# A change to a kernel

A Trainium2 kernel in raw Bass. Each change is traced through the code before it is run; then its result is given, and at the end why.

## The inputs

From the reference program:

~~~python
D_MODEL = 1024
BATCH = 1
SEQ = 512
DEPTH = 2
DEC_BATCH = 8
DEC_SEQ = 4
PAST_LEN = 4096
PAGE_SIZE = 128
MIX_WIDTH = D_MODEL
H_GLA = 4
DV_GLA = (MIX_WIDTH // 2) // H_GLA
DK_GLA = DV_GLA // 2
GATE_RANK = 16
GATE_TEMP = 16.0
H_RET = 4
DK_RET = (MIX_WIDTH // 2) // H_RET
DV_RET = DK_RET
D_FF = ((8 * D_MODEL // 3 + 127) // 128) * 128
CHUNK = 64
ROPE_BASE = 10000.0
EPS = 1e-6
PROJ_SIZES = (H_GLA * DK_GLA, H_GLA * DK_GLA, H_GLA * DV_GLA, H_GLA * DV_GLA, GATE_RANK,
              H_RET * DK_RET, H_RET * DK_RET, H_RET * DV_RET, H_RET * DV_RET)
PROJ_COLS = sum(PROJ_SIZES)
kernel_name = "hymba_gla_retnet_macaron_step"
_drawn_inputs = setup_inputs
def setup_inputs(seed: int = 0) -> dict:
    key = jax.random.key(seed)
    ks = jax.random.split(key, 16)
    f = jnp.float32
    nrm = lambda k, shape, s: jax.random.normal(k, shape, f) * s
    return {
        "x_prompt": nrm(ks[0], (BATCH, SEQ, D_MODEL), 1.0),
        "x_sample": nrm(ks[1], (DEC_BATCH, DEC_SEQ, D_MODEL), 1.0),
        "state_gla": nrm(ks[2], (DEPTH, DEC_BATCH, H_GLA, DK_GLA, DV_GLA), 2.0),
        "state_ret": nrm(ks[3], (DEPTH, DEC_BATCH, H_RET, DK_RET, DV_RET), 2.0),
        "norm_g": 1.0 + nrm(ks[4], (DEPTH, 6, D_MODEL), 0.05),
        "w1_gu": nrm(ks[5], (DEPTH, D_MODEL, 2 * D_FF), D_MODEL ** -0.5),
        "w1_down": nrm(ks[6], (DEPTH, D_FF, D_MODEL), D_FF ** -0.5),
        "w2_gu": nrm(ks[7], (DEPTH, D_MODEL, 2 * D_FF), D_MODEL ** -0.5),
        "w2_down": nrm(ks[8], (DEPTH, D_FF, D_MODEL), D_FF ** -0.5),
        "w_in": nrm(ks[9], (DEPTH, D_MODEL, PROJ_COLS), D_MODEL ** -0.5),
        "w_a2": nrm(ks[10], (DEPTH, GATE_RANK, H_GLA * DK_GLA), GATE_RANK ** -0.5),
        "b_a": nrm(ks[11], (DEPTH, H_GLA * DK_GLA), 0.1),
        "gn_gla": 1.0 + nrm(ks[12], (DEPTH, H_GLA * DV_GLA), 0.05),
        "gn_ret": 1.0 + nrm(ks[13], (DEPTH, H_RET * DV_RET), 0.05),
        "w_out": nrm(ks[14], (DEPTH, MIX_WIDTH, D_MODEL), MIX_WIDTH ** -0.5),
    }
def setup_inputs(seed=0):
    import zlib
    import numpy as np
    out = dict(_drawn_inputs(seed))
    spreads = {}
    factors = {}
    for name, (base, spread) in spreads.items():
        noise = np.random.default_rng([zlib.crc32(name.encode()), seed]).standard_normal(out[name].shape)
        drawn = base * np.exp(spread * noise) if base else spread * noise
        out[name] = __import__('jax').numpy.asarray(drawn.astype(out[name].dtype))
    for name, factor in factors.items():
        out[name] = (out[name] * factor).astype(out[name].dtype)
    return out
~~~

## The kernel

This version passes the check below. Parts that the changes do not touch are left out, as marked.

~~~python
from contextlib import ExitStack
import concourse.bass as bass
from concourse import mybir
F32 = mybir.dt.float32
F32R = mybir.dt.float32r
U8 = mybir.dt.uint8
ALU = mybir.AluOpType
ACT = mybir.ActivationFunctionType
AX = mybir.AxisListType
P = 128
EPS = 1e-6
LN_EXP = "natural_log_exp_and_others"
GATE_TEMP = 16.0
SPLIT_SLOTS = 4
UNITS = 4
UNIT_KT = 8
CH = 128
LEVELS = (64, 32, 16, 8, 4, 2, 1)
PLAIN_GROUPS = 3
TERM_INPUTS = (4, 5, 6, 0, 1, 2, 3)
C_ORDER = ("c11", "u2", "u3", "u4_c22", "c12", "c21")
class Signal:
    def __init__(self, sem, per_layer):
        self.sem, self.per = sem, per_layer
    def at(self, l, i):
        return l * self.per + (i + 1)
def const_layout(HR, T, TS, NS):
    cols, at = {}, 0
# ... lines 29 to 31 left out
        cols[name] = (at, at + n)
        at += n
    return cols, at
def trunk_kernel(nc, x_prompt, x_sample, state_gla, state_ret, norm_g, w1_gu, w1_down, w2_gu, w2_down,
                 w_in, w_a2, b_a, gn_gla, gn_ret, w_out, consts, masks,
                 y_prompt, y_sample, gla_p, ret_p, gla_s, ret_s, gammas):
    DEPTH, NS, HG, DKG, DV = state_gla.shape
    HR, DKR = state_ret.shape[2:4]
    TP, D = x_prompt.shape[1:]
    DS = x_sample.shape[1]
    TS = NS * DS
    T = TP + TS
    HALF = T // 2
    TA = 2 * CH
    TOK = (slice(0, TA), slice(TA, T))
    KD = D // P
    KP = KD // 2
    FF = w1_down.shape[1]
    KF = FF // P
    GR = w_a2.shape[1]
    NCH = TP // CH
    HA = HG + HR
    QT = HG * DKG // P
# ... lines 55 to 60 stand in the diff
    V_GLA = DEPTH * NN * KD
    V_RET = V_GLA + DEPTH * HG
    V_BA = V_RET + DEPTH * HR
# ... lines 64 to 74 left out
    DOWN_GROUPS, OUT_GROUPS = KD, KD // UNITS
    UP = (0, PLAIN_GROUPS + DOWN_GROUPS + len(IN_GROUPS) + OUT_GROUPS)
    DOWN = (UP[0] + PLAIN_GROUPS, UP[1] + PLAIN_GROUPS)
    WIN = DOWN[0] + DOWN_GROUPS
    WOUT = WIN + len(IN_GROUPS)
    GROUPS = DOWN[1] + DOWN_GROUPS
    NL = len(LEVELS)
    TILE0 = 2 * PLAIN_GROUPS
    NPAIR = KF - TILE0
    TH = T // 2
    KH = KD // 2
    NTERM = len(TERM_INPUTS)
    FIRST_HIGH = 4
    LATE = (NTERM - FIRST_HIGH) * KH
# ... lines 89 to 112 left out
    STATS_AT, SUMS_AT = (2, 2, 4), 3
# ... lines 114 to 119 left out
    with ExitStack() as ctx:
        def sb(name, shape, dt=F32):
            return ctx.enter_context(nc.sbuf_tensor(name, shape, dt))
        def sem(name):
            return ctx.enter_context(nc.semaphore(name))
        def sig(name, per_layer):
            return Signal(sem(name), per_layer)
        def overlay(*tensors):
            out = []
            with ExitStack() as place:
                for name, shape, dt in tensors:
                    out.append(place.enter_context(nc.sbuf_tensor(name, shape, dt)))
            return out
        x = sb("x", [P, KD, T])
        raw = sb("raw", [P, UNITS, UNIT_KT, P])
        w_hi = sb("w_hi", [P, SPLIT_SLOTS, UNIT_KT // 2, P], F32R)
        w_lo = sb("w_lo", [P, SPLIT_SLOTS, UNIT_KT // 2, P], F32R)
# ... lines 137 to 144 stand in the diff
        sq = sb("sq", [P, 2, T])
        tmp = sb("tmp", [P, 2, T])
# ... lines 147 to 152 stand in the diff
        xs_hi, xs_lo = overlay(("xs_hi", [P, KD, T], F32R), ("xs_lo", [P, KD, T], F32R))
        y, = overlay(("y", [P, KD, T], F32))
        _, held = overlay(("ahead_of_held", [P, KD * T], F32), ("held", [P, HELD, 2, P], F32R))
        ret_state, gla_state, v_gla_s, v_split, k_split = overlay(
            ("ret_state", [P, HR, NS, DV], F32), ("gla_state", [P, QT, NS, DV], F32),
            ("v_gla_s", [TS, HG, P], F32), ("v_split", [P, HA, P], F32R),
            ("k_split", [P, HR * P + QT * P], F32R))
# ... lines 160 to 165 stand in the diff
        _, t_2 = overlay(("ahead_of_t_2", [P, (LATE + TILE0) * T], F32), ("t_2", [P, KH, TH], F32))
        _, xn = overlay(("ahead_of_xn", [P, (KF + 9) * T], F32), ("xn", [P, 4, KH, TH], F32))
        _, first_t1 = overlay(("ahead_of_first_t1", [P, (KF + 17) * T], F32), ("first_t1", [P, 2, KH, TH], F32R))
        _, first_t3_hi = overlay(("ahead_of_first_t3", [P, (KF - 2) * T], F32), ("first_t3_hi", [P, KH, TH], F32R))
        _, first_t3_lo = overlay(("ahead_of_first_t3_lo", [P, (KF + 9) * T], F32), ("first_t3_lo", [P, KH, TH], F32R))
# ... lines 171 to 192 left out
        _, y_out, o_lo, o_hi = overlay(("ahead_of_v_t", [P, 7 * QT * T + QT * HALF], F32), ("y_out", [P, KD, T], F32),
                                       ("o_lo", [P, HA, T], F32R), ("o_hi", [P, HA, T], F32R))
        assert KD == HA == 2 * HR
        _, x_sq = overlay(("ahead_of_g_t", [P, (7 * QT + HA) * T + QT * HALF], F32), ("x_sq", [P, KD, T], F32))
        _, q_lvl = overlay(("ahead_of_g_t2", [P, (7 * QT + HA) * T + QT * HALF], F32), ("q_lvl", [P, QT, HALF], F32))
        _, w_third = overlay(("ahead_of_a_gla", [P, (7 * QT + 2 * HA + 2 * HR) * T + QT * HALF], F32),
                             ("w_third", [P, UNIT_KT, 2, P], F32R))
        _, w_fourth = overlay(("ahead_of_fourth", [P, 7 * QT * T + QT * HALF - 2 * UNIT_KT * P], F32),
# ... lines 201 to 207 left out
        ps = ctx.enter_context(nc.psum_tensor("ps", [P, 8, 512], F32))
        ps_row = ps.rearrange("p b c -> p (b c)")
        def pair(i):
            at = 2 * i * 512 + 512 - TA
# ... lines 212 to 217 stand in the diff
        def c(name, parts=P):
            a, b = cc[name]
# ... lines 220 to 225 stand in the diff
        cos, sin = c("cos"), c("sin")
        def gain(l, n, k):
            return vecs[:, bass.ds(l * (NN * KD) + (n * KD + k), 1)]
        def post_gain(l, q, k):
            return vecs[:, bass.ds(l * (NN * KD) + ((2 * q + 1) * KD + k), 1)]
# ... lines 231 to 234 left out
        raw_ready = [sem(f"raw_ready{i}") for i in range(UNITS)]
# ... lines 236 to 238 left out
        split_used = [sem(f"split_used{i}") for i in range(SPLIT_SLOTS)]
# ... lines 240 to 248 left out
        Y_AT = (0, KD + 1, 2 * KD + 3)
        y_sq, y_read = sig("y_sq", 3 * KD + 4), sig("y_read", 3 * KD + 4)
# ... lines 251 to 258 left out
        pair_loaded = [sem(f"pair_loaded{u}") for u in range(UNITS)]
        sum_ready, term_high, term_done = sig("sum_ready", 2 * NPAIR * 4), sig("term_high", 2 * NPAIR * NTERM), sig("term_done", 2 * NPAIR * NTERM)
        outer_ready, inner_ready = sig("outer_ready", 2 * (3 * NPAIR - 1)), sig("inner_ready", 2 * (4 * NPAIR + 1))
        t1_moved, t3_moved = sig("t1_moved", 2 * 2), sig("t3_moved", 2 * 2)
        kept_ready, c_ready = sig("kept_ready", 2 * NPAIR), sig("c_ready", 2 * NPAIR * len(C_ORDER))
# ... lines 264 to 269 stand in the diff
        swapped, rot_parts, rotated = sig("swapped", 2 * HR), sig("rot_parts", 2 * HR), sig("rotated", 2 * HR)
        silu_done = sig("silu_done", HA)
# ... lines 272 to 297 left out
        def wait(eng, signal, l, i):
            eng.wait_ge(signal.sem, signal.at(l, i))
        def split_slot(u, half):
            return 2 * (u % 2) + half
        def half_units(kt):
            return (0, 0, (kt + 1) // 2), (1, (kt + 1) // 2, kt // 2)
        UNIT_ORDER = tuple((u, half) for u in range(UNITS) for half in range(2))
        PAIR_ORDER = ((0, 0), (1, 0), (0, 1), (1, 1)) + UNIT_ORDER[4:]
        def wait_unit(eng, g, u):
            eng.wait_ge(split_used[split_slot(u, 1)], 2 * g + (u // 2 + 2))
# ... lines 308 to 322 left out
        def wait_done(eng, l, f, n, j):
            wait(eng, term_done, l, (f * NPAIR + n) * NTERM + j)
# ... lines 325 to 331 left out
        def wait_c(eng, l, f, n, which):
            wait(eng, c_ready, l, (f * NPAIR + n) * len(C_ORDER) + C_ORDER.index(which))
        def wait_slot(eng, l, f, n, j):
            if n:
                wait_done(eng, l, f, n - 1, j)
            elif j < SPLIT_SLOTS:
                eng.wait_ge(split_used[j], 2 * plain_end(l, f) + 1)
            elif (l, f) != (0, 0):
                wait_done(eng, l, f - 1, NPAIR - 1, j)
# ... lines 341 to 351 left out
        def xb_part(c_, part, n):
            if c_ == 0 and n < T1_MOVE + 1 + part:
                return first_t1[:, part]
# ... lines 355 to 360 stand in the diff
            wait_unit(eng, l * GROUPS + (WIN + (t - 1) // UNITS), (t - 1) % UNITS)
        def y_buf(q):
            return y_out if q == 1 else y
        held_ends = [sum(DOWN_KT[:u + 1]) * 2 * P for u in HELD_UNITS]
        needs = [min(n for n, end in enumerate(held_ends) if end >= min((k + 1) * T, held_ends[-1])) for k in range(KD)]
# ... lines 366 to 373 left out
        def weight_place(u, half, k0, n, keep, own=None):
            if own is not None:
                return own[:, k0:k0 + n, 0, :], own[:, k0:k0 + n, 1, :]
            if keep:
                at = sum(DOWN_KT[:u]) + k0
# ... lines 379 to 390 left out
        def _(sp):
            sp.dma_start(cst[:, :], consts[:, 0:TAB0]).then_inc(loaded, 16)
            for c_ in range(NCH // 2):
                sp.dma_start(x_tok[:, c_, :], x_prompt[0, c_ * P:(c_ + 1) * P, :]).then_inc(x_loaded[c_], 16)
            def unit(g, u, rows, kt):
                sp.wait_ge(split_ready[split_slot(u, 1)], 2 * g + (u // 2 + 1))
                sp.sem_inc(units_issued, 1)
                sp.dma_start(raw[:, u, 0:kt, :], rows.rearrange("(k p) m -> p k m", p=P)).then_inc(raw_ready[u], 16)
            def k_parts(g, w, l, cols, kts):
                k0 = 0
                for u in range(UNITS):
                    unit(g, u, w[l, k0 * P:(k0 + kts[u]) * P, cols], kts[u])
                    k0 += kts[u]
            def load_next(l, f, n, e, w_gu, w_down):
                u = 2 * (n % 2) + e
                if n < 2:
                    sp.wait_ge(split_ready[split_slot(u, 1)], 2 * plain_end(l, f) + (u // 2 + 1))
                elif e == 0:
                    wait_sum(sp, l, f, n - 2, SUM_ORDER[min(n - 2, 2)][3])
                    wait_term(sp, l, f, n - 2, 1)
                else:
                    wait_term(sp, l, f, n - 2, 6)
                if n < NPAIR:
                    col = (TILE0 + n) * P + e * FF
# ... lines 415 to 423 stand in the diff
                sp.dma_start(h_away[2 * l + f, :, t - AWAY0, :], low_away[:, :].bitcast(F32)).then_inc(sent_away, 16)
            def fetch(l, f, part):
                wait_done(sp, l, f, NPAIR - 1, part)
                t0, t1 = AWAY0 + part * KH, min(AWAY0 + (part + 1) * KH, AWAY1)
# ... lines 428 to 433 stand in the diff
                        unit(l * GROUPS + UP[f] + i, u, w_gu[l, :, bass.ds(i * (2 * P) + (u // 2 * P + u % 2 * FF), P)], KD)
                for n in range(2):
                    for e in range(2):
                        load_next(l, f, n, e, w_gu, w_down)
                load_next(l, f, 2, 0, w_gu, w_down)
                for n in range(NPAIR):
                    load_next(l, f, n + 2, 1, w_gu, w_down)
                    if AWAY0 <= TILE0 + n - 1 < AWAY1:
# ... lines 442 to 456 stand in the diff
                    for u in range(UNITS):
                        unit(l * GROUPS + (WIN + j), u, w_in[l, :, col + u * P:col + (u + 1) * P], KD)
                for j in range(OUT_GROUPS):
                    for u in range(UNITS):
                        unit(l * GROUPS + (WOUT + j), u, w_out[l, :, j * (UNITS * P) + u * P:j * (UNITS * P) + (u + 1) * P], KD)
                    if j == 0:
                        sp.wait_ge(in_read.sem, l * NIN + NIN)
# ... lines 464 to 471 left out
            sp.wait_ge(y_copied, 4)
            sp.dma_start(y_rows[:, 0:2, :], y_tok[:, 0:2, :]).then_inc(stored, 16)
            sp.wait_ge(y_copied, 6)
            sp.dma_start(y_rows[:, 2:4, 0:W], y_tok[:, 2:4, 0:W]).then_inc(stored, 16)
            sp.wait_ge(y_copied_dve, 2)
            sp.dma_start(y_rows[:, 2:4, W:2 * W], y_tok[:, 2:4, W:2 * W]).then_inc(stored, 16)
# ... lines 478 to 482 left out
        def _(pool):
# ... lines 484 to 486 left out
            def group(g, kts, order=UNIT_ORDER, keep=(), own={}):
                for i, (u, half) in enumerate(order):
                    _, k0, n = half_units(kts[u])[half]
                    hi, lo = weight_place(u, half, k0, n, u in keep, own.get(u))
                    pool.wait_ge(hi_split, g * (2 * UNITS) + (i + 1))
                    pool.tensor_tensor(lo, raw[:, u, k0:k0 + n, :], hi.bitcast(F32), ALU.subtract)\
                        .then_inc(split_ready[split_slot(u, half)], 1)
# ... lines 494 to 499 left out
            def mask_queries(l):
# ... lines 501 to 507 left out
                for n, src, dst in ((QT, q_dec, q_gla_s), (HR, q_r, q_ret_s)):
                    for b0, nb in ((0, NS - 1), (NS - 1, 1)):
                        t0, at, step_ = TP + b0 * DS, b0 * (TS + DS), (TS + DS if nb > 1 else DS)
# ... lines 511 to 520 left out
            for l in range(DEPTH):
                for f in range(2):
# ... lines 523 to 525 left out
                    for n, j in POOL_LOWS:
                        if j == 6 and n + 1 < NPAIR:
                            wait_sum(pool, l, f, n + 1, 1)
                        elif j == 6:
                            wait(pool, h_ready, l, f * KF + TILE0 + n - 1)
# ... lines 531 to 538 stand in the diff
                        pool.tensor_tensor(a_w[:, :, GR:2 * GR], a_raw[:, :, :], a_w[:, :, 0:GR].bitcast(F32),
                                           ALU.subtract).then_inc(a_split.sem, 1)
                        group(l * GROUPS + WIN, FULL_KT, own=THIRD_OWN)
                        with pool.Fori(1, len(IN_GROUPS)) as i:
                            group(l * GROUPS + WIN + i, FULL_KT)
# ... lines 544 to 548 left out
        def _(pe):
            for s in range(SPLIT_SLOTS):
                pe.sem_inc(split_used[s], 1)
            def wait_split(g, u, half):
                pe.wait_ge(split_ready[split_slot(u, half)], 2 * g + (u // 2 + 3))
# ... lines 554 to 559 left out
            def unit(g, u, kt, hi, lo, k0, bank, first, last, before_k=None, halves=(0, 1), turn=0):
                for half, h0, n in half_units(kt):
                    if half not in halves:
                        continue
                    s = split_slot(u, half)
                    wait_split(g, u, half)
                    for k in range(n):
                        if before_k:
                            before_k(k0 + h0 + k)
                        mm = products(w_hi[:, s, k, :], w_lo[:, s, k, :], hi, lo, k0 + h0 + k, bank, first and h0 + k == 0,
                                      last and h0 + k == kt - 1, turn=turn)
                    mm.then_inc(split_used[s], 1)
# ... lines 572 to 650 left out
            def ffn(l, f):
                g0 = l * GROUPS + UP[f]
# ... lines 653 to 657 left out
                unit(g0, 3, KD, xs_hi, xs_lo, 0, 6, True, True,
                     before_k=lambda k: pre_stats(l, 2 * f) if k == SUMS_AT else None)
                for i in range(1, PLAIN_GROUPS):
                    for par in range(2):
                        wait(pe, up_scaled, l, f * TILE0 + 2 * i + par - 2)
# ... lines 663 to 665 left out
                wait_c(pe, l, f, NPAIR - 1, "u4_c22")
                def wait_h(k):
                    if not AWAY0 <= k < AWAY1:
                        wait(pe, h_ready, l, f * KF + k)
                    elif (k - AWAY0) % KH == 0:
                        pe.wait_ge(fetched[(k - AWAY0) // KH], 16 * (2 * l + f + 1))
                def down_tile(m, par, before_k=None):
                    k0 = 0
                    for u in range(UNITS):
# ... lines 675 to 690 stand in the diff
                for a, order in ((0, (0, 1, 2, 3)), (1, (3, 0, 1, 2))):
                    for u in order:
                        for half, h0, n in half_units(DOWN_KT[u]):
                            s = split_slot(u, half)
# ... lines 695 to 697 left out
                            for k in range(n):
                                kx = starts[u] + h0 + k
                                mm = products(wh[:, k, :], wl[:, k, :], h_hi, h_lo, kx, 2, u == order[0] and h0 + k == 0,
                                              u == order[-1] and h0 + k == DOWN_KT[u] - 1, parts=(a,), turn=LATE)
                                if k == n - 1 and a == (0 if u in HELD_UNITS else 1):
                                    mm.then_inc(split_used[s], 1)
# ... lines 704 to 742 left out
            def level_scores(l, n):
# ... lines 744 to 749 left out
                for c_ in range(NCH):
                    for hh in range(QT):
                        at = (c_ * QT + hh) * (CH // 2)
# ... lines 753 to 1046 left out
        def _(act):
# ... lines 1048 to 1060 left out
            def split_high(g, u, kts, halves_of=(0, 1), keep=False, own=None):
                for half in halves_of:
                    if half == 0:
                        act.wait_ge(raw_ready[u], g * 16 + 16)
                    _, k0, n = half_units(kts[u])[half]
                    if not keep and own is None:
                        act.wait_ge(split_used[split_slot(u, half)], 2 * g + (u // 2 + 1))
                    hi, _ = weight_place(u, half, k0, n, keep, own)
                    act.activation(hi, raw[:, u, k0:k0 + n, :], ACT.Copy).then_inc(hi_split, 1)
# ... lines 1070 to 1124 left out
            def xb_split(l, f, c_):
                if c_ in (4, 5):
                    wait(act, xn_ready, l, f * KD + (KH - 1 if c_ == 4 else KD - 1))
                else:
                    if c_ != 2:
                        wait(act, t_ready, l, f * 4 + {6: 2, 0: 1, 1: 3, 3: 4}[c_] - 1)
                    if c_ in (2, 3):
                        act.wait_ge(split_used[SPLIT_SLOTS - 1], 2 * plain_end(l, f) + 1)
                act.activation(xb_part(c_, 0, 0), xb_source(c_), ACT.Copy).then_inc(xb_high.sem, 1)
            def move_part(l, f, n):
                if n in (T3_MOVE, T3_MOVE + 1):
                    act.wait_ge(xb_ready.sem, xb_ready.at(l, f * NTERM + 4))
                    act.activation(xb[:, 1, n - T3_MOVE], xb_part(1, n - T3_MOVE, 0), ACT.Copy).then_inc(t3_moved.sem, 1)
                elif n in (T1_MOVE, T1_MOVE + 1):
                    act.wait_ge(xb_ready.sem, xb_ready.at(l, f * NTERM + 3))
                    act.activation(xb[:, 0, n - T1_MOVE], xb_part(0, n - T1_MOVE, 0), ACT.Copy).then_inc(t1_moved.sem, 1)
            def keep(l, f, n):
# ... lines 1142 to 1146 left out
                act.activation(kept, ps[:, 0, 0:TH], ACT.Copy).then_inc(kept_ready.sem, 1)
            def silu_pair(l, f, n):
                wait_c(act, l, f, n, "c12")
                act.activation(tmp[:, 0, :], tmp[:, 0, :], ACT.Silu).then_inc(pair_silu.sem, 1)
            def pair_high(l, f, n):
                wait(act, h_made, l, f * NPAIR + n)
# ... lines 1153 to 1159 stand in the diff
                    term_split(l, f, n, 6)
                    pair_high(l, f, n - 1)
# ... lines 1162 to 1177 left out
            def up(l, f):
# ... lines 1179 to 1196 left out
                    term_split(l, f, 0, j)
                for n in range(NPAIR):
# ... lines 1199 to 1205 stand in the diff
                g = first_group(l + q // 2, (q + 1) % 3)
                for u, half in units:
                    split_high(g, u, FULL_KT, (half,))
            def split_before(l, q, g0, m):
# ... lines 1210 to 1214 left out
            def split_behind(l, q, g0, m):
                if q != 1:
                    split_high(g0 + m + 1, 1, DOWN_KT, (1,), keep=(m + 2 == KD))
                    split_high(g0 + m + 1, 2, DOWN_KT, keep=(m + 2 == KD))
                    split_high(g0 + m + 1, 3, DOWN_KT)
                elif m + 2 < KD - 1:
                    split_high(g0 + (m + 2) // UNITS, (m + 2) % UNITS, FULL_KT, own=w_third if m + 2 == KD - 2 else None)
# ... lines 1222 to 1242 stand in the diff
                        after_tile(l, m)
                if q == 1:
                    first_units(l, q, UNIT_ORDER[0:2])
                    wait(act, out_part_done, l, 0)
                    evict(l, q, KD - 2, TOK[0])
# ... lines 1248 to 1266 left out
                last = q == 2 and l == DEPTH - 1
# ... lines 1268 to 1446 left out
        def _(dve):
# ... lines 1448 to 1616 left out
            def up(l, f):
# ... lines 1618 to 1650 left out
                for n in range(NPAIR):
                    pair_window(l, f, n)
# ... lines 1653 to 1658 stand in the diff
                wait(dve, y_sq, l, Y_AT[q] + m)
                if m > 1:
                    wait(dve, acc_step, l, q * (KD - 2) + m - 2)
                cols = TOK[0] if q == 1 and m == KD - 2 else slice(0, T)
                dve.tensor_tensor(acc[:, cols], sq[:, 0, :] if m == 1 else acc[:, cols], sq[:, m % 2, cols], ALU.add)\
                   .then_inc(acc_step.sem, 1)
            def residual(l, q, pre=None):
# ... lines 1666 to 1668 left out
                for a in range(2):
# ... lines 1670 to 1675 left out
                    def add_y(j):
                        wait(dve, y_scaled, l, (2 * q + a) * KP + j)
                        xj = x[:, 2 * j:2 * j + 2, TOK[a]]
                        dve.tensor_tensor(xj, xj, y_buf(q)[:, 2 * j:2 * j + 2, TOK[a]], ALU.add).then_inc(x_ready.sem, 1)
# ... lines 1680 to 1706 left out
            def rotate(l, n):
                buf, scale = (q_r, 1.0) if n < HR else (k_r, DKR ** -0.5)
# ... lines 1709 to 1909 left out
            def update_sample_state(l, i):
# ... lines 1911 to 1913 left out
                if h < HG:
                    rows, q = slice(h % 2 * DKG, (h % 2 + 1) * DKG), h // 2
# ... lines 1916 to 1961 left out
                    o = dve.tensor_copy(cst[i * TS:(i + 1) * TS, cc[name][0]:cc[name][1]], c(name, TS))
            o.then_inc(tables_spread, 1)
# ... lines 1964 to 1971 stand in the diff
                        wait(dve, pre_ready, l, 1)
                        dve.wait_ge(tables_loaded, 16 * l + 16)
# ... lines 1974 to 2045 left out
                for m in range(KD):
                    add_squares(l, 1, m)
                    for i in DELTAS_BEHIND.get(m, ()) if m > 1 else ():
                        update_sample_state(l, i)
                        if i + 2 < HA:
# ... lines 2051 to 2058 stand in the diff
                dve.tensor_copy(y_tok[:, c_, W:2 * W], ps[:, 2 * c_ + 1, :]).then_inc(y_copied_dve, 1)
            dve.wait_ge(y_turned, 5)
            dve.tensor_copy(y_tok[0:TS, NCH, W:2 * W], ps[0:TS, 2, :]).then_inc(y_copied_dve, 1)
# ... lines 2062 to 2065 left out
def _tables(np, HR, DKR, TP, NS, DS):
    TS = NS * DS
    T = TP + TS
    cols, n = const_layout(HR, T, TS, NS)
# ... lines 2070 to 2075 left out
    half = DKR // 2
# ... lines 2077 to 2104 left out
def kernel(**inputs):
# ... lines 2106 to 2112 left out
    DEPTH, NS, HG, DKG, DV = given["state_gla"].shape
    HR, DKR = given["state_ret"].shape[2:4]
    B, TP, D = given["x_prompt"].shape
    DS = given["x_sample"].shape[1]
# ... lines 2117 to 2127 left out
~~~

## The check

Each version is built for the chip and then run in the instruction-level simulator with its race detector on. The run must end, and the outputs must be finite and agree with the reference within bounds. A version can fail by a data race, a semaphore race, a deadlock, NaN or inf, wrong values, a read of memory that it has not written, or a refusal by the build. The simulator fills memory that was never written with NaN and refuses most reads of bytes that still belong to an earlier tile. The race detector takes semaphore waits and drains, with what follows from them, as order. Queue order serves between TensorE's matmuls and transposes, except in the row-tile case below; on another engine it does not order a compute instruction's write after an earlier compute instruction's read, whatever the distance. It also counts as data races, when nothing orders them, two engines on one PSUM bank and 32-partition quadrant, reads included; two matmuls from different row tiles of one tiling mode into one bank and quadrant; and two Pool instructions in which different Q7 cores both read or both write the same 16 partitions, the cores being counted from each operand's start partition. A wait on an engine's compute instruction covers its earlier compute instructions. Most reads of SBUF or PSUM bytes last written under another tensor's name are refused, padding included.

## Change 1, to the kernel above

~~~diff
--- before.py
+++ after.py
@@ -55,6 +55,13 @@
     NN = norm_g.shape[1]
     DOWN_KT = [(KF + UNITS - 1 - u) // UNITS for u in range(UNITS)]
     FULL_KT = [KD] * UNITS
+    KPAIRS, ROW_PAIRS = 3, 3
+    BK = 2 * KPAIRS
+    BLOCK_KT = [(KF - BK) // UNITS] * UNITS
+    BLOCK_ROWS = 2 * ROW_PAIRS
+    DOWN_ORDER, DOWN_HIGHS = (0, 2, 3, 1, 5, 4, 6), (0, 1, 3, 2, 4, 5, 6)
+    DOWN_BANK, DOWN_SUM_BANK = {0: 4, 2: 5, 4: 6, 3: 7}, {1: 4, 2: 5, 3: 6, 4: 7}
+    BLOCK_BEHIND = (UNITS, 2, 2)
     HELD_UNITS = (0, 1, 2)
     HELD = sum(DOWN_KT[u] for u in HELD_UNITS)
     cc, _ = const_layout(HR, T, TS, NS)
@@ -137,8 +144,10 @@
         TAB0 = cc["cos"][0]
         cst = sb("cst", [P, TAB0])
         late_hi, late_lo = overlay(("late_hi", [P, 2, KH, P], F32R), ("late_lo", [P, 3, KH, P], F32R))
+        dt_last, down_u2 = overlay(("dt_last", [P, 2, 4, T // 2], F32R), ("down_u2", [P, T // 2], F32))
         tab = sb("tab", [P, consts.shape[1] - TAB0])
         msk = sb("msk", [P, masks.shape[1]], U8)
+        down_lo1, = overlay(("down_lo1", [P, KPAIRS, P], F32R))
         rstd_pre = sb("rstd_pre", [P, T])
         acc = sb("acc", [P, T])
         low_away, = overlay(("low_away", [P, T], F32R))
@@ -147,6 +156,7 @@
         vecs = sb("vecs", [P, NV])
         chunk_decay = sb("chunk_decay", [P, QT, NCH + NS])
         last_hi, = overlay(("last_hi", [P, KH, P], F32R))
+        down_hi5, down_lo0 = overlay(("down_hi5", [P, KPAIRS, P], F32R), ("down_lo0", [P, KPAIRS, P], F32R))
         s_gla = sb("s_gla", [P, 2, 2, QT, DV])
         a_raw = sb("a_raw", [P, KD, GR])
         a_w = sb("a_w", [P, KD, 2 * GR], F32R)
@@ -160,6 +170,8 @@
         _, v_spread, k_spread = overlay(
             ("ahead_of_spread", [P, (HR + QT) * NS * DV + HG * P], F32), ("v_spread", [P, HA, P], F32),
             ("k_spread", [P, HR + QT, P], F32))
+        _, down_his = overlay(("ahead_of_down_his", [P, 4 * T], F32), ("down_his", [P, 5, KPAIRS, P], F32R))
+        _, dt_first = overlay(("ahead_of_dt_first", [P, KD * T], F32), ("dt_first", [P, 2, 2, 4, TH], F32R))
         xb, = overlay(("xb", [P, NTERM, 2, KH, TH], F32R))
         sb("xs_place", [P, 2 * KD * T])
         h_lo, h_hi = overlay(("h_lo", [P, KF, T], F32R), ("h_hi", [P, KF, T], F32R))
@@ -212,6 +224,12 @@
             return ps_row[:, at:at + T]
         def bank_part(bank, a):
             return ps[:, bank, 512 - TA:512] if a == 0 else ps[:, bank + 1, 0:T - TA]
+        def row_half(p, a):
+            return ps[:, 2 * p, 512 - TH:512] if a == 0 else ps[:, 2 * p + 1, 0:TH]
+        def row_pair(p):
+            at = 2 * p * 512 + 512 - TH
+            return ps_row[:, at:at + T]
+        HALVES = (slice(0, TH), slice(TH, T))
         ROOM = 512 - (T - TA)
         STATS_PLACE = ((slice(0, TA), ps[:, 0, 0:TA]), (slice(TA, TA + ROOM), ps[:, 1, T - TA:512]),
                        (slice(TA + ROOM, T), ps[:, 3, T - TA:T - TA + T - TA - ROOM]))
@@ -220,6 +238,28 @@
             return tab[0:parts, a - TAB0:b - TAB0] if a >= TAB0 else cst[0:parts, a:b]
         term_hi = [w_hi[:, j] for j in range(SPLIT_SLOTS)] + [late_hi[:, 0], late_hi[:, 1], last_hi[:, :, :]]
         term_lo = [w_lo[:, j] for j in range(SPLIT_SLOTS)] + [late_lo[:, j] for j in range(NTERM - SPLIT_SLOTS)]
+        down_hi = [down_his[:, j] for j in range(5)] + [down_hi5[:, :, :], down_his[:, 0]]
+        down_lo = [down_lo0[:, :, :], down_lo1[:, :, :], w_lo[:, 0:KPAIRS, 2, :], w_lo[:, 0:KPAIRS, 3, :],
+                   w_hi[:, 0:KPAIRS, 2, :], w_hi[:, 0:KPAIRS, 3, :], down_lo0[:, :, :]]
+        DT_AT = {3: 0, 4: 1, 6: 2, 2: 3}
+        def dt_part(kp, part):
+            return dt_first[:, kp, part] if kp < 2 else dt_last[:, part]
+        def dt_source(kp):
+            buf = tmp[:, :, :] if kp == 0 else y[:, 2 * kp - 2:2 * kp, :]
+            return buf.rearrange("p k (h t) -> p (k h) t", h=2)
+        def down_raw(k, e):
+            return raw[:, 0:KPAIRS, BLOCK_KT[0] + 2 * k + e, :]
+        def down_sum_place(i):
+            return ps[:, DOWN_SUM_BANK[i], 0:KPAIRS * P].rearrange("p (k m) -> p k m", k=KPAIRS)
+        def down_source(j):
+            if j in (0, 1, 6):
+                return {0: down_raw(0, 0), 1: down_raw(1, 0), 6: down_raw(1, 1)}[j]
+            return down_sum_place({3: 1, 2: 2, 4: 3, 5: 4}[j])
+        def down_input(j, kp, part):
+            if j in DT_AT:
+                return dt_part(kp, part)[:, DT_AT[j], :]
+            k, cols = 2 * kp + (j != 0), HALVES[j == 5]
+            return (h_hi[:, k, cols], h_lo[:, (k + LATE) % KF, cols])[part]
         kept, u_2, u_3 = rstd_pre[:, 0:TH], acc[:, 0:TH], acc[:, TH:T]
         h_away = nc.dram_tensor("h_away", [2 * DEPTH, P, NAWAY, T], F32).ap()
         ident, ones, eps = c("ident"), c("ones"), c("eps")
@@ -264,6 +304,12 @@
         pair_silu, h_made = sig("pair_silu", 2 * NPAIR), sig("h_made", 2 * NPAIR)
         sent_away, fetched = sem("sent_away"), [sem(f"fetched{i}") for i in range(3)]
         hh_ready, h_ready = sig("hh_ready", 2 * KF), sig("h_ready", 2 * KF)
+        down_loaded = [sem(f"down_loaded{i}") for i in range(KPAIRS)]
+        dt_step, dt_high, dt_low = sig("dt_step", 2 * 5 * KPAIRS), sig("dt_high", 2 * KPAIRS), sig("dt_low", 2 * KPAIRS)
+        down_sum, down_high = sig("down_sum", 2 * 4 * ROW_PAIRS), sig("down_high", 2 * NTERM * ROW_PAIRS)
+        down_low, down_done = sig("down_low", 2 * NTERM * ROW_PAIRS), sig("down_done", 2 * NTERM * ROW_PAIRS)
+        down_kept, combined = sig("down_kept", 2 * ROW_PAIRS), sig("combined", 2 * 4 * ROW_PAIRS)
+        row_added = sig("row_added", 2 * BLOCK_ROWS)
         in_read = sig("in_read", NIN)
         z_ready, z_abs, z_min = sig("z_ready", 1), sig("z_abs", 1), sig("z_min", 1)
         z_exp, z_ln, log_gate, b_ready = sig("z_exp", 1), sig("z_ln", 1), sig("log_gate", 1), sig("b_ready", 1)
@@ -355,6 +401,8 @@
             if c_ == 1 and n < T3_MOVE + 1 + part:
                 return (first_t3_hi, first_t3_lo)[part][:, :, :]
             return xb[:, c_, part]
+        def down_at(f, r, j, order):
+            return (f * ROW_PAIRS + r) * NTERM + order.index(j)
         def wait_away(eng, l, f, t):
             eng.wait_ge(sent_away, 16 * ((2 * l + f) * NAWAY + t - AWAY0 + 1))
         def wait_in_tile(eng, l, t):
@@ -415,9 +463,9 @@
                     sp.dma_start(raw[:, u, :, :], w_gu[l, :, col:col + P].rearrange("(k p) m -> p k m", p=P))\
                         .then_inc(pair_loaded[u], 16)
                 else:
-                    k0 = sum(DOWN_KT[:u])
-                    sp.dma_start(raw[:, u, 0:DOWN_KT[u], :],
-                                 w_down[l, k0 * P:(k0 + DOWN_KT[u]) * P, 0:P].rearrange("(k p) m -> p k m", p=P))\
+                    k0 = BK + sum(BLOCK_KT[:u])
+                    sp.dma_start(raw[:, u, 0:BLOCK_KT[u], :],
+                                 w_down[l, k0 * P:(k0 + BLOCK_KT[u]) * P, 0:P].rearrange("(k p) m -> p k m", p=P))\
                         .then_inc(raw_ready[u], 16)
             def send_away(l, f, t):
                 wait(sp, h_ready, l, f * KF + t)
@@ -428,6 +476,13 @@
                 wait_away(sp, l, f, t1 - 1)
                 sp.dma_start(h_lo[:, t0 - AWAY0:t1 - AWAY0, :].bitcast(F32), h_away[2 * l + f, :, t0 - AWAY0:t1 - AWAY0, :])\
                     .then_inc(fetched[part], 16)
+            def down_blocks(l, f, r, w_down):
+                if r:
+                    sp.wait_ge(down_low.sem, down_low.at(l, down_at(f, r - 1, 6, DOWN_HIGHS)))
+                for kp in range(KPAIRS):
+                    rows = w_down[l, 2 * kp * P:(2 * kp + 2) * P, 2 * r * P:(2 * r + 2) * P]
+                    sp.dma_start(raw[:, kp, BLOCK_KT[kp]:BLOCK_KT[kp] + 4, :].rearrange("p (k r) m -> p k (r m)", k=2),
+                                 rows.rearrange("(k p) m -> p k m", p=P)).then_inc(down_loaded[kp], 16)
             def ffn(l, f, w_gu, w_down):
                 with sp.Fori(0, PLAIN_GROUPS) as i:
                     for u in range(UNITS):
@@ -442,15 +497,23 @@
                         send_away(l, f, TILE0 + n - 1)
                     if n + 3 < NPAIR + 2:
                         load_next(l, f, n + 3, 0, w_gu, w_down)
+                down_blocks(l, f, 0, w_down)
                 for part in range(3):
                     fetch(l, f, part)
-                with sp.Fori(1, DOWN_GROUPS // 2) as m:
-                    k_parts(l * GROUPS + DOWN[f] + m, w_down, l, bass.ds(m * P, P), DOWN_KT)
+                for m in range(1, BLOCK_ROWS):
+                    for u in range(UNITS):
+                        k0 = BK + sum(BLOCK_KT[:u])
+                        unit(l * GROUPS + DOWN[f] + m, u, w_down[l, k0 * P:(k0 + BLOCK_KT[u]) * P, m * P:(m + 1) * P],
+                             BLOCK_KT[u])
+                    if m % 2 and m + 1 < BLOCK_ROWS:
+                        down_blocks(l, f, (m + 1) // 2, w_down)
+                sp.wait_ge(down_low.sem, down_low.at(l, down_at(f, ROW_PAIRS - 1, 6, DOWN_HIGHS)))
+                k_parts(l * GROUPS + DOWN[f] + KD - 2, w_down, l, slice((KD - 2) * P, (KD - 1) * P), DOWN_KT)
                 if f == 0:
-                    wait_done(sp, l, f, NPAIR - 1, 6)
+                    sp.wait_ge(down_done.sem, down_done.at(l, down_at(f, ROW_PAIRS - 1, 6, DOWN_ORDER)))
+                    sp.wait_ge(combined.sem, combined.at(l, (f * ROW_PAIRS + ROW_PAIRS - 1) * 4 + 3))
                     sp.dma_start(tab[:, :], consts[:, TAB0:]).then_inc(tables_loaded, 16)
-                with sp.Fori(DOWN_GROUPS // 2, DOWN_GROUPS) as m:
-                    k_parts(l * GROUPS + DOWN[f] + m, w_down, l, bass.ds(m * P, P), DOWN_KT)
+                k_parts(l * GROUPS + DOWN[f] + KD - 1, w_down, l, slice((KD - 1) * P, KD * P), DOWN_KT)
             for l in range(DEPTH):
                 ffn(l, 0, w1_gu, w1_down)
                 for j, (_, col) in enumerate(IN_GROUPS):
@@ -531,8 +594,9 @@
                         elif (n, j) == (1, 0):
                             wait(pool, h_ready, l, f * KF + TILE0 - 1)
                         term_low(l, f, n, j)
-                    with pool.Fori(0, DOWN_GROUPS - 1) as i:
-                        group(l * GROUPS + DOWN[f] + i, DOWN_KT)
+                    with pool.Fori(0, BLOCK_ROWS) as i:
+                        group(l * GROUPS + DOWN[f] + i, BLOCK_KT)
+                    group(l * GROUPS + DOWN[f] + KD - 2, DOWN_KT)
                     group(l * GROUPS + DOWN[f] + KD - 1, DOWN_KT, keep=HELD_UNITS)
                     if f == 0:
                         wait(pool, a_high, l, 0)
@@ -675,16 +739,52 @@
                         unit(l * GROUPS + DOWN[f] + m, u, DOWN_KT[u], h_hi, h_lo, k0, 2 * par, u == 0, u == UNITS - 1,
                              before_k=before_k, turn=LATE)
                         k0 += DOWN_KT[u]
-                down_tile(0, 0, before_k=wait_h)
-                down_tile(1, 1)
-                with pe.Fori(1, DOWN_GROUPS // 2 - 1) as i:
-                    for par in range(2):
-                        pe.wait_ge(y_read.sem, l * y_read.per + i * 2 + (Y_AT[2 * f] + par - 1))
-                        down_tile(i * 2 + par, par)
+                for r in range(ROW_PAIRS):
+                    for e in range(2):
+                        m = 2 * r + e
+                        if r:
+                            wait(pe, y_read, l, Y_AT[2 * f] + m - 2)
+                        for u in range(UNITS):
+                            if e and u == BLOCK_BEHIND[r]:
+                                down_terms(l, f, r)
+                            row_unit(l, f, m, u, wait_h if m == 0 else None)
+                    if BLOCK_BEHIND[r] == UNITS:
+                        down_terms(l, f, r)
                 wait(pe, y_read, l, Y_AT[2 * f] + KD - 4)
                 down_tile(KD - 2, 0)
                 wait(pe, y_read, l, Y_AT[2 * f] + KD - 3)
                 last_down_tile(l, f)
+            def row_unit(l, f, m, u, before_k=None):
+                g, p = l * GROUPS + DOWN[f] + m, m % 2
+                for half, h0, n in half_units(BLOCK_KT[u]):
+                    s = split_slot(u, half)
+                    wait_split(g, u, half)
+                    for k in range(h0, h0 + n):
+                        kx = BK + sum(BLOCK_KT[:u]) + k
+                        if before_k:
+                            before_k(kx)
+                        first, last = kx == BK, kx == KF - 1
+                        for i, (w, v, kv) in enumerate(((w_hi, h_hi, kx), (w_hi, h_lo, (kx + LATE) % KF), (w_lo, h_hi, kx))):
+                            for a in range(2):
+                                ends = last and i == 2 and p == 1 and (a == 1 or BLOCK_BEHIND[m // 2] < UNITS)
+                                mm = pe.matmul(row_half(p, a), w[:, s, k - h0, :], v[:, kv, HALVES[a]],
+                                               start=(first and i == 0), stop=ends)
+                    mm.then_inc(split_used[s], 1)
+            def down_terms(l, f, r):
+                if r == 0:
+                    pe.wait_ge(dt_low.sem, dt_low.at(l, f * KPAIRS + KPAIRS - 1))
+                pe.wait_ge(down_low.sem, down_low.at(l, down_at(f, r, 5, DOWN_HIGHS)))
+                for j in DOWN_ORDER:
+                    if j == 6:
+                        pe.wait_ge(down_low.sem, down_low.at(l, down_at(f, r, 6, DOWN_HIGHS)))
+                    own = j in DOWN_BANK
+                    out = ps[:, DOWN_BANK[j], 0:TH] if own else {1: row_half(0, 0), 5: row_half(0, 1), 6: row_half(1, 0)}[j]
+                    ends = own or j != 6 or BLOCK_BEHIND[r] == UNITS
+                    for kp in range(KPAIRS):
+                        for i, (w, part) in enumerate(((down_hi, 0), (down_hi, 1), (down_lo, 0))):
+                            mm = pe.matmul(out, w[j][:, kp, :], down_input(j, kp, part),
+                                           start=(own and kp == 0 and i == 0), stop=(ends and kp == KPAIRS - 1 and i == 2))
+                    mm.then_inc(down_done.sem, 1)
             def last_down_tile(l, f):
                 g = l * GROUPS + DOWN[f] + KD - 1
                 starts = [sum(DOWN_KT[:u]) for u in range(UNITS)]
@@ -1153,7 +1253,7 @@
                 act.activation(h_hi[:, TILE0 + n, :], tmp[:, 1, :], ACT.Copy).then_inc(hh_ready.sem, 1)
             def down_split(l, f, u, half):
                 wait_done(act, l, f, NPAIR - 1, split_slot(u, half))
-                split_high(l * GROUPS + DOWN[f], u, DOWN_KT, (half,))
+                split_high(l * GROUPS + DOWN[f], u, BLOCK_KT, (half,))
             def pair_window(l, f, n):
                 more = n + 1 < NPAIR
                 if n:
@@ -1199,7 +1299,7 @@
                     pair_window(l, f, n)
                 pair_high(l, f, NPAIR - 1)
                 for u in (2, 3):
-                    split_high(l * GROUPS + DOWN[f], u, DOWN_KT)
+                    split_high(l * GROUPS + DOWN[f], u, BLOCK_KT)
             def first_units(l, q, units):
                 if q == 2 and l == DEPTH - 1:
                     return
@@ -1222,21 +1322,65 @@
                 elif m + 2 < KD:
                     split_high(g0 + (m + 2) // UNITS, (m + 2) % UNITS, FULL_KT, (1,), own=w_fourth)
             def evict(l, q, m, cols=slice(0, T)):
-                tile = pair((2 if q == 1 else 0) + m % 2)[:, cols]
+                tile = row_pair(m % 2) if q != 1 and m < BLOCK_ROWS else pair((2 if q == 1 else 0) + m % 2)[:, cols]
                 if m >= 2:
                     wait(act, acc_step, l, q * (KD - 2) + max(m - 2, 1) - 1)
                 act.activation(sq[:, m % 2, cols], tile, ACT.Square).then_inc(y_sq.sem, 1)
                 act.activation(y_buf(q)[:, m, cols], tile, ACT.Copy, scale=post_gain(l, q, m))\
                     .then_inc(y_read.sem, 1)
+            def down_term_high(l, f, r, j):
+                if j in (0, 1, 6):
+                    for kp in range(KPAIRS):
+                        act.wait_ge(down_loaded[kp], 16 * ((2 * l + f) * ROW_PAIRS + r + 1))
+                else:
+                    act.wait_ge(down_sum.sem, down_sum.at(l, (f * ROW_PAIRS + r) * 4 + (2 if j == 4 else 3)))
+                if j == 6:
+                    act.wait_ge(down_done.sem, down_done.at(l, down_at(f, r, 0, DOWN_ORDER)))
+                act.activation(down_hi[j], down_source(j), ACT.Copy).then_inc(down_high.sem, 1)
+            def down_keep(l, f, r):
+                act.wait_ge(down_done.sem, down_done.at(l, down_at(f, r, 0, DOWN_ORDER)))
+                act.activation(tmp[:, 0, 0:TH], ps[:, DOWN_BANK[0], 0:TH], ACT.Copy).then_inc(down_kept.sem, 1)
+            def row_evict(l, q, m):
+                act.wait_ge(row_added.sem, row_added.at(l, q // 2 * BLOCK_ROWS + m))
+                evict(l, q, m)
+            def block_rows(l, q, g0):
+                f = q // 2
+                for kp in range(KPAIRS):
+                    act.wait_ge(dt_step.sem, dt_step.at(l, (f * KPAIRS + kp) * 5 + 4))
+                    act.activation(dt_part(kp, 0), dt_source(kp), ACT.Copy).then_inc(dt_high.sem, 1)
+                for r in range(ROW_PAIRS):
+                    if r:
+                        for u in (2, 3):
+                            split_high(g0 + 2 * r, u, BLOCK_KT)
+                    for j in DOWN_HIGHS[0:NTERM - 1]:
+                        down_term_high(l, f, r, j)
+                    for u in range(UNITS):
+                        split_high(g0 + 2 * r + 1, u, BLOCK_KT)
+                    if r == 0:
+                        for u in (0, 1):
+                            split_high(g0 + 2, u, BLOCK_KT)
+                    down_keep(l, f, r)
+                    down_term_high(l, f, r, 6)
+                    row_evict(l, q, 2 * r)
+                    if r == 1:
+                        for u in (0, 1):
+                            split_high(g0 + 4, u, BLOCK_KT)
+                    if r + 1 < ROW_PAIRS:
+                        row_evict(l, q, 2 * r + 1)
             def post_norm(l, q, g0, last_unit, after_tile=None):
                 if q != 1:
                     act.preload_act_table_set(LN_EXP)
                 if q == 0:
                     act.wait_ge(a_loaded, l * 16 + 16)
                     act.activation(a_w[:, :, 0:GR], a_raw[:, :, :], ACT.Copy).then_inc(a_high.sem, 1)
-                for m in range(KD - 1 if q != 1 else KD - 2):
+                if q != 1:
+                    block_rows(l, q, g0)
+                for m in range(0 if q == 1 else BLOCK_ROWS - 1, KD - 1 if q != 1 else KD - 2):
                     split_before(l, q, g0, m)
-                    wait_unit(act, *last_unit(g0, m))
+                    if q != 1 and m < BLOCK_ROWS:
+                        act.wait_ge(row_added.sem, row_added.at(l, q // 2 * BLOCK_ROWS + m))
+                    else:
+                        wait_unit(act, *last_unit(g0, m))
                     evict(l, q, m)
                     split_behind(l, q, g0, m)
                     if after_tile:
@@ -1653,6 +1797,90 @@
                 take_c(l, f, NPAIR - 1, "c21")
                 pair_product(l, f, NPAIR - 1)
                 pair_low(l, f, NPAIR - 1)
+            def input_blocks(l, f, kp):
+                at, x4 = (f * KPAIRS + kp) * 5, dt_source(kp)
+                k = 2 * kp
+                wait(dve, h_ready, l, f * KF + KF - 1)
+                dve.tensor_tensor(x4.rearrange("p (k h) t -> p k h t", k=2),
+                                  h_hi[:, k:k + 2, :].bitcast(F32).rearrange("p k (h t) -> p k h t", h=2),
+                                  h_lo[:, k + LATE:k + LATE + 2, :].bitcast(F32).rearrange("p k (h t) -> p k h t", h=2),
+                                  ALU.add).then_inc(dt_step.sem, 1)
+                dve.wait_ge(dt_step.sem, dt_step.at(l, at))
+                dve.tensor_tensor(x4[:, 0, :], x4[:, 1, :], x4[:, 0, :], ALU.subtract).then_inc(dt_step.sem, 1)
+                dve.wait_ge(dt_step.sem, dt_step.at(l, at + 1))
+                dve.tensor_tensor(x4[:, 1, :], x4[:, 3, :], x4[:, 1, :], ALU.subtract).then_inc(dt_step.sem, 1)
+                dve.wait_ge(dt_step.sem, dt_step.at(l, at + 2))
+                dve.tensor_tensor(x4[:, 3, :], x4[:, 3, :], x4[:, 0, :], ALU.subtract).then_inc(dt_step.sem, 1)
+                dve.wait_ge(dt_step.sem, dt_step.at(l, at + 3))
+                dve.tensor_tensor(x4[:, 2, :], x4[:, 2, :], x4[:, 3, :], ALU.subtract).then_inc(dt_step.sem, 1)
+            def input_low(l, f, kp):
+                dve.wait_ge(dt_high.sem, dt_high.at(l, f * KPAIRS + kp))
+                dve.tensor_tensor(dt_part(kp, 1), dt_source(kp), dt_part(kp, 0).bitcast(F32), ALU.subtract)\
+                   .then_inc(dt_low.sem, 1)
+            def down_sums(l, f, r):
+                at = (f * ROW_PAIRS + r) * 4
+                for kp in range(KPAIRS):
+                    dve.wait_ge(down_loaded[kp], 16 * ((2 * l + f) * ROW_PAIRS + r + 1))
+                if r:
+                    dve.wait_ge(combined.sem, combined.at(l, (f * ROW_PAIRS + r) * 4 - 1))
+                else:
+                    wait_c(dve, l, f, NPAIR - 1, "c21")
+                dve.tensor_tensor(down_sum_place(1), down_raw(0, 1), down_raw(1, 1), ALU.add).then_inc(down_sum.sem, 1)
+                dve.wait_ge(down_sum.sem, down_sum.at(l, at))
+                dve.tensor_tensor(down_sum_place(2), down_sum_place(1), down_raw(0, 0), ALU.subtract).then_inc(down_sum.sem, 1)
+                dve.tensor_tensor(down_sum_place(3), down_raw(0, 0), down_raw(0, 1), ALU.subtract).then_inc(down_sum.sem, 1)
+                dve.wait_ge(down_sum.sem, down_sum.at(l, at + 1))
+                dve.tensor_tensor(down_sum_place(4), down_raw(1, 0), down_sum_place(2), ALU.subtract).then_inc(down_sum.sem, 1)
+            def down_term_low(l, f, r, j):
+                dve.wait_ge(down_high.sem, down_high.at(l, down_at(f, r, j, DOWN_HIGHS)))
+                dve.tensor_tensor(down_lo[j], down_source(j), down_hi[j].bitcast(F32), ALU.subtract).then_inc(down_low.sem, 1)
+            def combine_rows(l, f, r):
+                at = (f * ROW_PAIRS + r) * 4
+                def wait_term_done(j):
+                    dve.wait_ge(down_done.sem, down_done.at(l, down_at(f, r, j, DOWN_ORDER)))
+                dve.wait_ge(down_kept.sem, down_kept.at(l, f * ROW_PAIRS + r))
+                wait_term_done(2)
+                dve.tensor_tensor(down_u2[:, :], ps[:, DOWN_BANK[2], 0:TH], tmp[:, 0, 0:TH], ALU.add).then_inc(combined.sem, 1)
+                wait_term_done(3)
+                dve.wait_ge(combined.sem, combined.at(l, at))
+                dve.tensor_tensor(tmp[:, 0, TH:T], ps[:, DOWN_BANK[3], 0:TH], down_u2[:, :], ALU.add).then_inc(combined.sem, 1)
+                down_term_low(l, f, r, 6)
+                wait_term_done(5)
+                dve.wait_ge(combined.sem, combined.at(l, at + 1))
+                dve.tensor_tensor(row_pair(0), row_pair(0), tmp[:, 0, :], ALU.add).then_inc(row_added.sem, 1)
+                wait_term_done(4)
+                if r:
+                    dve.wait_ge(row_added.sem, row_added.at(l, f * BLOCK_ROWS + 2 * r - 1))
+                dve.tensor_tensor(tmp[:, 1, 0:TH], ps[:, DOWN_BANK[4], 0:TH], down_u2[:, :], ALU.add).then_inc(combined.sem, 1)
+                dve.wait_ge(combined.sem, combined.at(l, at + 2))
+                dve.tensor_tensor(tmp[:, 1, TH:T], ps[:, DOWN_BANK[3], 0:TH], tmp[:, 1, 0:TH], ALU.add)\
+                   .then_inc(combined.sem, 1)
+            def add_second_row(l, f, r):
+                dve.wait_ge(down_done.sem, down_done.at(l, down_at(f, r, 6, DOWN_ORDER)))
+                wait_unit(dve, l * GROUPS + DOWN[f] + 2 * r + 1, UNITS - 1)
+                dve.wait_ge(combined.sem, combined.at(l, (f * ROW_PAIRS + r) * 4 + 3))
+                dve.tensor_tensor(row_pair(1), row_pair(1), tmp[:, 1, :], ALU.add).then_inc(row_added.sem, 1)
+            def down(l, f):
+                q = 2 * f
+                input_blocks(l, f, 0)
+                input_blocks(l, f, 1)
+                input_low(l, f, 0)
+                input_blocks(l, f, 2)
+                input_low(l, f, 1)
+                down_sums(l, f, 0)
+                input_low(l, f, 2)
+                for r in range(ROW_PAIRS):
+                    for j in DOWN_HIGHS[0:NTERM - 1]:
+                        down_term_low(l, f, r, j)
+                    if r:
+                        add_squares(l, q, 2 * r - 1)
+                    combine_rows(l, f, r)
+                    add_squares(l, q, 2 * r)
+                    add_second_row(l, f, r)
+                    if r + 1 < ROW_PAIRS:
+                        down_sums(l, f, r + 1)
+                for m in range(BLOCK_ROWS - 1, KD):
+                    add_squares(l, q, m)
             def add_squares(l, q, m):
                 if m == 0 or m == KD - 1:
                     return
@@ -1964,8 +2192,7 @@
             dve.wait_ge(tables_spread, 1)
             for l in range(DEPTH):
                 up(l, 0)
-                for m in range(KD):
-                    add_squares(l, 0, m)
+                down(l, 0)
                 residual(l, 0, pre=(l, 1))
                 for t in IN_ORDER:
                     if t == IN_ORDER[0]:
@@ -2051,8 +2278,7 @@
                             mask_values(l, i + 2)
                 residual(l, 1, pre=(l, 2))
                 up(l, 1)
-                for m in range(KD):
-                    add_squares(l, 2, m)
+                down(l, 1)
                 residual(l, 2, pre=(l + 1, 0) if l + 1 < DEPTH else None)
             dve.wait_ge(y_turned, 4)
             for c_ in range(NCH // 2, NCH):
~~~

### Trace

1. The hunks in order.
- Constants: `BK` is 6, `BLOCK_KT` is four 4s, plus term orders, banks and `BLOCK_BEHIND = (4, 2, 2)`.
- Overlays: `dt_last`/`down_u2` at `tab`, `down_lo1` at `rstd_pre`, `down_hi5`/`down_lo0` at `s_gla`, `down_his` and `dt_first` at the base shared with `xb` and `y`.
- PSUM helpers: `row_half`, `row_pair`.
- Views: `down_hi`, `down_lo`, `dt_part`, `dt_source`, `down_raw`, `down_source`, `down_input`.
- New semaphores, and `down_at`.
- SP: first down loads, `down_blocks`, unrolled rows, table reload. Pool: six groups with `BLOCK_KT`.
- PE: `row_unit`, `down_terms`. ACT: `evict` place, `block_rows`, a shorter loop in `post_norm`.
- DVE: `input_blocks`, sums, lows, combines, `down`.

2. Sizes. T = 544, TH = 272, KD = 8, KF = 22, NPAIR = 16, KH = 4, LATE = 12, and `DOWN_KT` is (6, 6, 5, 5). The rows use k tiles 6..21, four units of 4, and the blocks use k tiles 0..5. `down_raw` reads `raw` at 4 + 2k + e, so 4..7. The row units fill 0..3, so the two never overlap.

3. PSUM. `row_half(0, 0)` is bank 0 columns 240..511 and `row_half(0, 1)` is bank 1 columns 0..271. `row_pair(0)` starts at 240 and covers exactly both, and p = 1 uses banks 2 and 3. Sums are 384 columns in banks 4..7. Term outputs reuse those banks: is a sum overwritten before its low part is taken? `down_terms` waits `down_low` for j = 5, index 5 of `DOWN_HIGHS`, so the lows of 0, 1, 3, 2, 4, 5 are all complete. That closes it.

4. VectorE operands. `down_sum_place(2)` takes one PSUM sum and `raw`. Sum 4 takes `raw` and one PSUM sum. The combines take one PSUM tensor and one from `tmp` or `down_u2`. The page "PSUM — Partial Sum Buffer" in the Trainium skill allows at most one PSUM tensor input, and no added instruction has two. The PSUM writes are fp32.

5. Could ACT and DVE meet in one sum bank? ACT's first PSUM high is j = 3, which waits sum index 3, meaning all four sums. Each `down_term_low` waits the high of its own j, while ACT moves on to another bank. For r = 1, `down_sums` waits `combined` index 3 of r = 0. The read of bank 4 by `down_keep` is covered, since `combine_rows` waited `down_kept`. No conflict.

6. Split slots. `BLOCK_KT` halves have n = 2, slots 0..1 of the third axis, while `down_lo[2..5]` use positions 2 and 3. Group 6 returns to halves of three and writes position 2. Its unit 0 needs `split_used[0]` at 2g + 1, which includes row 5 unit 2. For r = 2 the terms are issued before that unit, and PE matmuls complete in order. The terms have therefore read `w_hi` and `w_lo` by then. `raw` is guarded by `sp.wait_ge(down_low.sem, ...)` for j = 6 of r = 2.

7. `tmp`. `dt_source(0)` lives there, and `down_keep` writes `tmp[:, 0, 0:TH]` after term 0, behind PE's `dt_low` wait. For r = 1, ACT has already waited `row_added` of row 0, whose add read `tmp[:, 0]`. `tmp[:, 1]` is rewritten after `row_added` index 2r - 1. All are ordered.

8. The shared base. Between `y, = overlay(...)` and `xb, = overlay(...)` the printed lines hold only overlays, so all start at one address. `y` covers bytes 0..17407 with 2176 per tile. `dt_first` starts at 8·544·4 = 17408 and ends at 34816. `held` has the same range, but it is written only for group 7. Does that come after the r = 2 terms? The evict of row 5 waits `row_added` index 5, which follows `down_done` of j = 6, so yes.

9. `down_his` starts at 4·544·4 = 8704 and has five blocks of 3·128·4 = 1536 bytes: block 0 is 8704..10239, block 1 10240..11775, block 4 14848..16383. `y[:, 4]` is 8704..10879. So evicting row 4 writes over block 0 and part of block 1. `dt_source(1)` and `dt_source(2)` use y tiles 0..3, and rows 0..3 are evicted there, away from `down_his`.

10. Who reads block 0 last? The list ends in `down_his[:, 0]`, so `down_hi[6]` is block 0 again. PE reads it in term 6, the last of `DOWN_ORDER = (0, 2, 3, 1, 5, 4, 6)`. Who writes `y[:, 4]`? In `block_rows`, r = 2, ACT runs `down_keep`, `down_term_high(l, f, r, 6)` and `row_evict(l, q, 4)`, which ends in `act.activation(y_buf(q)[:, m, cols], tile, ACT.Copy, ...)`. For q = 0 and 2, `y_buf` is `y`.

11. Is that write ordered after term 6? `row_evict` waits `row_added` index 4. DVE posts that from the add on `row_pair(0)`, after `wait_term_done(5)`, position 4 of `DOWN_ORDER`. Terms 4 and 6 come later on PE. `evict` also waits `acc_step` at q·6 + max(2, 1) - 1, the squares of row 2, which DVE did in an earlier trip. ACT's other waits in this trip are `down_done` for j = 0 (in `down_keep` and before the high of 6), the sums and loads, and `split_used` for row 4's units 2 and 3 and for row 5. Unit 2 of row 5 needs only unit 0's use, and unit 3 only unit 1's; with `BLOCK_BEHIND[2] = 2` both precede the terms. None implies term 6.

12. Does the opposite direction order it? Term 6 waits `down_low` of j = 6, which DVE posts before the add on row 4. PE can thus start term 6 before the evict, but nothing makes it finish before the evict's Copy. Once term 5 is done, PE still has nine matmuls of term 4 and nine of term 6, while DVE needs one add and ACT one Square before the Copy. The write of `y[:, 4]` and PE's read of `down_his[:, 0]` are unordered in both `f` passes. Block 1 feeds term 1, which is before term 5, so it is safe.

13. Do other rows share this? Row 5's evict waits term 6 through `row_added` index 5. For r = 0 and 1 the evicted tiles are 0..3. Only row 4 is exposed.

14. The rest, briefly. `dt_last` ends at 8704 bytes and `down_u2` at 9792, under the 10240 of `late_hi`/`late_lo`. The table reload waits the last `down_done` and `combined`. `down_lo1` needs 1536 of the 2176 bytes of `rstd_pre`. The second-row add on banks 2 and 3 waits both term 6 and unit 3 of its row.

15. Weighing. The counts, banks and slots trace clean. The one hole is the row 4 evict against the stationary operand of term 6 in the last row pair. It exists whatever the timing. If the Copy came first, term 6's read would also be one of bytes under another name. The race detector works from order, so a data race on SBUF is the forecast.

Verdict before the run: it fails with a data race (chance of passing: 7 in 100).

### Result

The version deadlocked.

~~~text
DeadlockException: Deadlock detected!
simulate(): machine quiescent with 24 timeline(s) still parked — deadlock:
  core 0 I-1521: parked on SemWait { wait: SyncWait { sync_type: semaphore, id: 118, ant_name: Some("hi_split"), wait_mode: sem_ge_reg, wait_value: None, wait_reg: Some("Pool_tmp_1518") }, receive_overhead_ns: 35 }
  core 0 I-21705: parked on SemWait { wait: SyncWait { sync_type: semaphore, id: 111, ant_name: Some("raw_ready0"), wait_mode: sem_ge_imm, wait_value: Some(96), wait_reg: None }, receive_overhead_ns: 4 }
  core 0 I-231: parked on SemWait { wait: SyncWait { sync_type: semaphore, id: 189, ant_name: Some("down_low"), wait_mode: sem_ge_imm, wait_value: Some(7), wait_reg: None }, receive_overhead_ns: 0 }
  core 0 I-26454: parked on SemWait { wait: SyncWait { sync_type: semaphore, id: 191, ant_name: Some("down_kept"), wait_mode: sem_ge_imm, wait_value: Some(1), wait_reg: None }, receive_overhead_ns: 11 }
  core 0 I-5110: parked on SemWait { wait: SyncWait { sync_type: semaphore, id: 189, ant_name: Some("down_low"), wait_mode: sem_ge_imm, wait_value: Some(7), wait_reg: None }, receive_overhead_ns: 29 }
[cut]
~~~

## Trying a fix

The printed part (the message is cut) shows a cycle. ACT waits `raw_ready0` for 96 = 5·16 + 16, group 5, row 2 of layer 0: the `if r == 0:` split added ahead of `down_keep`. SP loads that row only after `down_blocks` for r = 1, which waits `down_low` 7, the low of j = 6. DVE takes that low after `down_kept` 1, which ACT's parked stream has yet to post. PE's term 6 waits for the same 7. Pool's `hi_split` wait follows. A repair must post the keep and high 6 before ACT asks for row 2. Moving the split behind row 0's evict, as r = 1 has it, keeps SP's guard on `raw`. The race of steps 9 to 12 remains, so row 4's evict gets a wait for term 6.

~~~diff
--- before.py
+++ after.py
@@ -1357,14 +1357,12 @@
                     for u in range(UNITS):
                         split_high(g0 + 2 * r + 1, u, BLOCK_KT)
-                    if r == 0:
-                        for u in (0, 1):
-                            split_high(g0 + 2, u, BLOCK_KT)
                     down_keep(l, f, r)
                     down_term_high(l, f, r, 6)
+                    if r + 1 == ROW_PAIRS:
+                        act.wait_ge(down_done.sem, down_done.at(l, down_at(f, r, 6, DOWN_ORDER)))
                     row_evict(l, q, 2 * r)
-                    if r == 1:
+                    if r + 1 < ROW_PAIRS:
                         for u in (0, 1):
-                            split_high(g0 + 4, u, BLOCK_KT)
-                    if r + 1 < ROW_PAIRS:
+                            split_high(g0 + 2 * r + 2, u, BLOCK_KT)
                         row_evict(l, q, 2 * r + 1)
             def post_norm(l, q, g0, last_unit, after_tile=None):
~~~

The keep and high 6 now need only terms already issuable, so `down_low` 7 releases SP before row 2 is split. The order of `hi_split` posts is unchanged. The new wait before row 4's evict is met by row 5's units 0 and 1, split earlier, and by a low that DVE takes before row 4's add. The main risk is a further race or value fault behind the deadlock, in code that has not yet run; a pass is somewhat likelier than not. Chance of passing: 68 in 100.

The patched version passed the check.

The run confirms that moving the split of row 2's units 0 and 1 behind row 0's evict breaks the cycle; the patched version was not run on a chip. It gives up splitting them ahead of `down_keep`. The row 4 wait was not tested alone. It orders more than needed: the Square waits for term 6 too, though the Copy alone writes `y[:, 4]`. The words "A repair must" above were too strict: loading row 2's units 0 and 1 on SP ahead of `down_blocks` for r = 1 would break the printed cycle too, since those loads fill `raw` 0..3 and the blocks lie at 4..7.

## Why change 1 failed

The deciding rule is program order within an engine: instructions after an unmet wait stay behind it, as the printed code and the parked waits show. Before the change, SP's loads of rows 1 and up waited for Pool's earlier lows in the same slots, and no wait on `down_low` stood ahead of them. A chip would hang too: the Trainium skill's page "Debugging Trainium Hangs" lists unsatisfiable semaphore waits as a cause.

The trace in hindsight. No step followed SP's issue order against ACT's. Step 6 treated `raw` only for reuse, and step 15 declared "The counts, banks and slots trace clean" with no liveness check. It was assumed that a load written later in SP's program arrives whenever ACT asks for it. For r = 1 the splits of row 4's units 0 and 1 come after the high of term 6, so only r = 0 closes the cycle. Step 15 also called the row 4 race the one hole.

No run reported that race of steps 9 to 12: the failing version stopped in r = 0, and the patched version already held a wait against it. The ordering argument stands on the printed code. In the patched version ACT waits `down_done` for term 6 of the last row pair before `row_evict(l, q, 2 * r)`, so PE's read of `down_his[:, 0]` comes before the Copy into `y[:, 4]`.

To carry over. When a change inserts a wait into an engine's program, check for each later instruction there, such as a load, whether any engine needs its result before doing the work that the wait depends on; check separately each trip that a branch such as `if r == 0` sets apart.
